# A change to a kernel

A Trainium2 kernel in Tile for eight cores. Each change is traced through the code before it is run; then its result is given, and at the end why.

## The inputs

From the reference program:

~~~python
D_MODEL = 1024
BATCH = 1
SEQ = 2048
DEPTH = 1
HEAD_DIM = 64
A_Q_HEADS = 8
A_KV_HEADS = 2
A_WINDOW = 128
B_GROUPS = ((128, 1), (512, 4), (2048, 16))
B_HEADS_PER_GROUP = 8
A_WIDTH = A_Q_HEADS * HEAD_DIM
B_WIDTH = B_HEADS_PER_GROUP * HEAD_DIM
N_BRANCHES = 2
N_BUCKETS = 32
MAX_DISTANCE = 1024
REL_HEADS = A_Q_HEADS + len(B_GROUPS) * B_HEADS_PER_GROUP
PROJ_SIZES = (A_WIDTH, A_KV_HEADS * HEAD_DIM, A_KV_HEADS * HEAD_DIM,
              len(B_GROUPS) * B_WIDTH, len(B_GROUPS) * B_WIDTH, len(B_GROUPS) * B_WIDTH,
              A_WIDTH, B_WIDTH, N_BRANCHES * D_MODEL)
IN_WIDTH = sum(PROJ_SIZES)
EPS = 1e-6
NEG_INF = -1e30
kernel_name = "hybrid_gated_window_dilated_attention_block"
_drawn_inputs = setup_float32
def setup_float32(seed: int = 0) -> dict:
    key = jax.random.key(0)
    ks = jax.random.split(key, 16)
    f32 = jnp.float32
    x = jax.random.normal(ks[0], (BATCH, SEQ, D_MODEL), f32)
    norm_gain = 1.0 + 0.02 * jax.random.normal(ks[1], (DEPTH, D_MODEL), f32)
    w_in = jax.random.normal(ks[2], (DEPTH, D_MODEL, IN_WIDTH), f32) * D_MODEL ** -0.5
    q_norm_a = 1.0 + 0.02 * jax.random.normal(ks[3], (DEPTH, HEAD_DIM), f32)
    k_norm_a = 1.0 + 0.02 * jax.random.normal(ks[4], (DEPTH, HEAD_DIM), f32)
    q_norm_b = 1.0 + 0.02 * jax.random.normal(ks[5], (DEPTH, HEAD_DIM), f32)
    k_norm_b = 1.0 + 0.02 * jax.random.normal(ks[6], (DEPTH, HEAD_DIM), f32)
    sink_a = 0.5 * jax.random.normal(ks[7], (DEPTH, A_Q_HEADS), f32)
    rel_bias = 0.5 * jax.random.normal(ks[8], (N_BUCKETS, REL_HEADS), f32)
    w_branch_a = jax.random.normal(ks[9], (DEPTH, A_WIDTH, D_MODEL), f32) * A_WIDTH ** -0.5
    w_branch_b = jax.random.normal(ks[10], (DEPTH, B_WIDTH, D_MODEL), f32) * B_WIDTH ** -0.5
    b_merge = 0.1 * jax.random.normal(ks[11], (DEPTH, N_BRANCHES, D_MODEL), f32)
    w_out = jax.random.normal(ks[12], (DEPTH, D_MODEL, D_MODEL), f32) * D_MODEL ** -0.5
    return {"x": x, "norm_gain": norm_gain, "w_in": w_in, "q_norm_a": q_norm_a,
            "k_norm_a": k_norm_a, "q_norm_b": q_norm_b, "k_norm_b": k_norm_b,
            "sink_a": sink_a, "rel_bias": rel_bias, "w_branch_a": w_branch_a,
            "w_branch_b": w_branch_b, "b_merge": b_merge, "w_out": w_out}
def setup_float32(seed=0):
    import zlib
    import numpy as np
    out = dict(_drawn_inputs(seed))
    spreads = {}
    factors = {'norm_gain': 8.0,
     'q_norm_a': 8.0,
     'k_norm_a': 8.0,
     'q_norm_b': 8.0,
     'k_norm_b': 8.0,
     'sink_a': 8.0,
     'rel_bias': 3.027,
     'b_merge': 8.0}
    for name, (base, spread) in spreads.items():
        noise = np.random.default_rng([zlib.crc32(name.encode()), seed]).standard_normal(out[name].shape)
        drawn = base * np.exp(spread * noise) if base else spread * noise
        out[name] = jnp.asarray(drawn.astype(out[name].dtype))
    for name, factor in factors.items():
        out[name] = (out[name] * factor).astype(out[name].dtype)
    return out
def setup_inputs():
    return {k: jnp.asarray(v).astype(jnp.bfloat16) for k, v in setup_float32(0).items()}
~~~

## The kernel

This version passes the check below.

~~~python
import math
import ml_dtypes
import numpy as np
import concourse.bass as bass
from concourse import mybir
from concourse.dve_ops import TENSOR_TENSOR_REDUCE_ADD_MIN
from concourse.kernels.custom_comms.mesh import tile_mesh_alltoall_device
from concourse.libnrt import PhysicalAddress, get_dma_mask_from_physical
from concourse.masks import make_identity
from concourse.replica_groups import logical_to_physical_core_id
F32 = mybir.dt.float32
BF = mybir.dt.bfloat16
FH = mybir.dt.float16
AF = mybir.ActivationFunctionType
OP = mybir.AluOpType
AX = mybir.AxisListType
PSUM = bass.MemoryType.PSUM
DRAM = bass.MemoryType.DRAM
S = 2048
D = 1024
NT = 16
KD = 8
EPS = 1e-6
NEG = -1e30
ALL = [list(range(8))]
DIL = (1, 1, 4, 16)
HALF = (128, 64, 64, 64)
def input_shard_spec():
    return {"sink_a": (None, ("core_a", "core_b", "hbm"))}
def _bucket(rel):
    half = 16
    me = 8
    n = np.abs(rel)
    nf = np.maximum(n, me).astype(np.float32)
    large = me + (
        np.log(nf / np.float32(me)).astype(np.float32)
        / np.float32(math.log(1024 / me))
        * np.float32(half - me)
    ).astype(np.int32)
    large = np.minimum(large, half - 1)
    return (rel > 0).astype(np.int32) * half + np.where(n < me, n, large)
def _onehots():
    oh = np.zeros((33, 4, 512), np.float32)
    j = np.arange(512)
    rel = j - 255
    for g in range(4):
        ok = np.abs(rel) <= HALF[g]
        b = _bucket(rel * DIL[g])
        oh[b[ok], g, j[ok]] = 1.0
        oh[32, g, j[~ok]] = 1.0
    return oh.astype(ml_dtypes.bfloat16)
def kernel(tc, ins, outs):
    nc = tc.nc
    x = ins["x"]
    out = outs[0]
    w_in = ins["w_in"]
    pid = nc.sync.partition_id()
    PE = nc.tensor
    oh_dram = nc.inline_tensor(_onehots(), name="bucket_onehot")
    from contextlib import ExitStack
    with ExitStack() as st:
        cst = st.enter_context(tc.tile_pool(name="cst", bufs=1))
        dram = st.enter_context(tc.tile_pool(name="dram", bufs=1, space=DRAM))
        wk = st.enter_context(tc.tile_pool(name="wk", bufs=2))
        pp = st.enter_context(tc.tile_pool(name="pp", bufs=2, space=PSUM))
        xo = cst.tile([128, 2, D], BF, name="xo")
        po = nc.sync.snap(pid + 0)
        for c in range(4):
            h = c % 2
            nc.sync.dma_start(
                xo[64 * h : 64 * h + 64, c // 2, :],
                x[0, c * 512 : (c + 1) * 512, :].rearrange("(s i) d -> i s d", i=64)[:, bass.ds(po, 1), :].rearrange(
                    "i s d -> i (s d)"))
        rows = cst.tile([32, 128], BF, name="rows")
        nc.vector.memset(rows[:], 0.0)
        nc.sync.dma_start(rows[0:8, :], ins["norm_gain"][0, :].rearrange("(k p) -> k p", p=128))
        wraw = cst.tile([128, KD, 896], BF, name="wraw", tag="w16a")
        kv = (pid >> 2) * 64
        hd = pid * 64
        def load_w(slot, base, o, n):
            o = nc.sync.snap(o)
            for g in range(n):
                nc.sync.dma_start(
                    wraw[:, :, (slot + g) * 64 : (slot + g + 1) * 64],
                    w_in[0, :, base + 512 * g : base + 512 * g + 512][:, bass.ds(o, 64)].rearrange(
                        "(k p) c -> p k c", p=128),
                )
        load_w(0, 0, hd, 1)
        load_w(1, 768, hd, 3)
        load_w(4, 512, kv, 1)
        load_w(5, 2304, hd, 3)
        load_w(8, 640, kv, 1)
        load_w(9, 3840, hd, 3)
        load_w(12, 5376, hd, 2)
        rbh = cst.tile([33, 4], BF, name="rbh")
        nc.vector.memset(rbh[:], NEG)
        nc.sync.dma_start(
            rbh[0:32, :], ins["rel_bias"][:, :].rearrange("b (g h) -> b g h", h=8)[:, :, bass.ds(po, 1)].rearrange(
                "b g h -> b (g h)"))
        oh = cst.tile([33, 4, 512], BF, name="oh", tag="yRA")
        nc.sync.dma_start(oh[:], oh_dram[:, :, :])
        rows2 = cst.tile([32, 128], BF, name="rows2")
        nc.vector.memset(rows2[:], 0.0)
        nc.sync.dma_start(rows2[8:24, :], ins["b_merge"][0].rearrange("g d -> (g d)").rearrange("(k p) -> k p", p=128))
        for col, nm in enumerate(("q_norm_a", "q_norm_b", "k_norm_a", "k_norm_b")):
            nc.sync.dma_start(
                rows2[24 + col : 25 + col, :].rearrange("p (h c) -> p h c", h=2),
                ins[nm][0:1, :].unsqueeze(1).to_broadcast([1, 2, 64]))
        sink_b = cst.tile([128, 1], BF, name="sink_b")
        nc.sync.dma_start(sink_b[:], ins["sink_a"][0:1, 0:1].to_broadcast([128, 1]))
        idf = cst.tile([128, 128], F32, name="idf")
        make_identity(nc, idf[:])
        idb = cst.tile([128, 128], BF, name="idb")
        nc.vector.tensor_copy(idb[:], idf[:])
        idh = cst.tile([128, 128], FH, name="idh")
        nc.vector.tensor_copy(idh[:], idf[:])
        idp = cst.tile([128, 128], BF, name="idp")
        nc.vector.tensor_copy(
            idp[:].rearrange("p (s c i) -> p s c i", s=8, c=4), idf[:].rearrange("p (c s i) -> p s c i", s=8, c=4))
        mhalf = cst.tile([128, 8], F32, name="mhalf")
        nc.gpsimd.memset(mhalf[:], -0.5)
        warm = cst.tile([128, 1], F32, name="warm")
        nc.scalar.activation(warm[:], idf[:, 0:1], AF.Tanh)
        gps = pp.tile([128, 32], BF, name="gps", tag="acc", bufs=1)
        PE.transpose(gps[:], rows[:], idb[0:32, 0:32])
        gain = cst.tile([128, KD], F32, name="gain")
        nc.vector.tensor_copy(gain[:], gps[:, 0:8])
        so = cst.tile([128, 2], F32, name="so")
        ro = cst.tile([128, 2], F32, name="ro")
        hTo = cst.tile([128, 4, 64, KD], FH, name="hTo")
        hT = cst.tile([128, 4, 8, 64 * KD], FH, name="hT", tag="big")
        for j in range(2):
            junk = wk.tile([128, D], BF, name="junk", tag="ptS")
            nc.scalar.activation(junk[:], xo[:, j, :], AF.Square, accum_out=so[:, j : j + 1])
            nc.gpsimd.tensor_scalar(so[:, j : j + 1], so[:, j : j + 1], 1.0 / D, EPS, op0=OP.mult, op1=OP.add)
            nc.gpsimd.tensor_tensor(ro[:, j : j + 1], so[:, j : j + 1], mhalf[:, 0:1], op=OP.pow)
            xh = wk.tile([128, D], FH, name="xh", tag="ptS")
            nc.vector.tensor_scalar_mul(xh[:], xo[:, j, :], ro[:, j : j + 1])
            ps = pp.tile([128, KD, 128], FH, name="xop", tag="tr")
            for k in range(KD):
                PE.transpose(ps[:, k, :], xh[:, k * 128 : (k + 1) * 128], idh[:])
            for h in range(2):
                nc.vector.tensor_tensor(
                    hTo[:, 2 * j + h, :, :].rearrange("p i k -> p k i"), ps[:, :, 64 * h : 64 * h + 64],
                    gain[:].unsqueeze(2).to_broadcast([128, KD, 64]), op=OP.mult)
        with tc.collective(replica_groups=ALL, shared_outs=[hT[:]], sems=4) as cc:
            for c in range(4):
                inc = cc.remote_dma_broadcast_einops(
                    hT[:, c], hTo[:, c].rearrange("p i k -> p (i k)"), remote_sem=cc.sems[c], repeat="R p f -> S p R f")
                cc.wait_inc(cc.sems[c], inc, acquire=[hT[:, c]])
        hTv = hT[:].rearrange("p c r (i k) -> p (c r i) k", k=KD)
        hTov = hTo[:].rearrange("p c i k -> p (c i) k")
        bps = pp.tile([128, 32], BF, name="bps", tag="acc", bufs=1)
        PE.transpose(bps[:], rows2[:], idb[0:32, 0:32])
        cols = cst.tile([128, 32], F32, name="cols")
        nc.vector.tensor_copy(cols[:], bps[:])
        bm = cst.tile([128, 16], F32, name="bm")
        nc.vector.tensor_scalar_mul(bm[:], cols[:, 8:24], 0.5)
        hg = cst.tile([128, 2], F32, name="hg")
        nc.vector.scalar_tensor_tensor(hg[:], cols[:, 24:26], 0.125, cols[:, 26:28], op0=OP.mult, op1=OP.mult)
        sink = cst.tile([128, 1], F32, name="sink")
        nc.vector.tensor_copy(sink[:], sink_b[:])
        kT = cst.tile([128, 2, S], FH, name="kT", tag="kT")
        qz = [cst.tile([128, S], FH, name=f"qz{g}") for g in range(4)]
        for g in range(4):
            lo = 64 if g in (0, 2) else 0
            nc.gpsimd.memset(qz[g][lo : lo + 64, :], 0.0)
        va = cst.tile([128, NT, 66], BF, name="va")
        vs1 = cst.tile([128, 17, 66], BF, name="vs1")
        vs4 = cst.tile([128, 4, 5, 66], BF, name="vs4")
        vs16 = cst.tile([128, 16, 66], BF, name="vs16")
        nc.gpsimd.memset(va[:, :, 64:65], 1.0)
        nc.gpsimd.memset(vs1[:, :, 64:65], 1.0)
        nc.gpsimd.memset(vs4[:, :, :, 64:65], 1.0)
        nc.gpsimd.memset(vs16[:, :, 64:65], 1.0)
        vd = dram.tile([2, S, 64], BF, name="vd")
        sgT = cst.tile([128, 8, 256], BF, name="sgT")
        nd = [cst.tile([128, NT, 66], F32, name=f"nd{g}") for g in range(4)]
        ndd = dram.tile([2, S, 66], F32, name="ndd")
        bias = [None] * 4
        def make_bias(g):
            bsk = dram.tile([128 * 512 + 512], BF, name=f"bsk{g}")
            lhs = wk.tile([33, 128], BF, name="rbrep")
            nc.vector.tensor_copy(lhs[:], rbh[:, g : g + 1].to_broadcast([33, 128]))
            pl = pp.tile([128, 512], F32, name="pl", tag="sc")
            PE.matmul(pl[:], lhs[:], oh[:, g, :], start=True, stop=True)
            lrep = wk.tile([128, 512], BF, name="lrep", tag="sq")
            nc.vector.tensor_copy(lrep[:], pl[:])
            nc.sync.dma_start(bsk[0 : 128 * 512].rearrange("(p j) -> p j", p=128), lrep[:])
            n = 384 if g == 0 else 256
            bt = cst.tile([128, n], BF, name=f"bias{g}")
            c0 = 255 - (128 if g == 0 else 64)
            src = bsk[c0 : c0 + 128 * 511].rearrange("(p j) -> p j", j=511)[:, 0:n]
            nc.sync.dma_start(bt[:], src)
            bias[g] = bt
        qns = {}
        sgs = {}
        def proj_tile(t):
            pq = pp.tile([128, 512], F32, name="pq", tag="pq")
            pv = pp.tile([128, 384], F32, name="pv", tag="pv", bufs=1)
            for k in range(KD):
                lh = hTv[:, t * 128 : (t + 1) * 128, k]
                PE.matmul(pq[:], lh, wraw[:, k, 0:512], start=(k == 0), stop=(k == KD - 1))
                PE.matmul(pv[:], lh, wraw[:, k, 512:896], start=(k == 0), stop=(k == KD - 1))
            vz = wk.tile([128, 6, 64], BF, name="vz", bufs=3)
            nc.scalar.activation(vz[:], pv[:].rearrange("p (h c) -> p h c", c=64), AF.Copy)
            th = wk.tile([128, 2, 64], F32, name="th")
            nc.scalar.activation(th[:], pv[:, 256:384].rearrange("p (h c) -> p h c", c=64), AF.Tanh, scale=0.5)
            sq = wk.tile([128, 512], F32, name="sq")
            nc.scalar.activation(sq[:], pq[:], AF.Square)
            s8 = wk.tile([128, 8], F32, name="s8")
            nc.vector.tensor_reduce(s8[:], sq[:].rearrange("p (h c) -> p h c", c=64), axis=AX.X, op=OP.add)
            nc.gpsimd.tensor_scalar(s8[:], s8[:], 1.0 / 64, EPS, op0=OP.mult, op1=OP.add)
            r8 = wk.tile([128, 8], F32, name="r8")
            nc.gpsimd.tensor_tensor(r8[:], s8[:], mhalf[:, 0:8], op=OP.pow)
            qn = wk.tile([128, 512], FH, name="qn", bufs=4)
            nc.vector.tensor_tensor(
                qn[:].rearrange("p (h c) -> p h c", c=64), pq[:].rearrange("p (h c) -> p h c", c=64),
                r8[:].unsqueeze(2).to_broadcast([128, 8, 64]), op=OP.mult)
            qns[t] = qn
            sg = wk.tile([128, 2, 64], BF, name="sg", bufs=4)
            nc.vector.scalar_tensor_tensor(sg[:], th[:], 1.0, vz[:, 4:6, :], op0=OP.add, op1=OP.mult)
            sgs[t] = sg
            nc.gpsimd.tensor_copy(va[:, t, 0:64], vz[:, 0, :])
            nc.gpsimd.tensor_copy(vs1[(64 if t else 0) : (128 if t else 64), t, 0:64], vz[0:64, 1, :])
            nc.gpsimd.tensor_copy(vs1[0:64, t + 1, 0:64], vz[64:128, 1, :])
            nc.sync.dma_start(
                vd[:, t * 128 : (t + 1) * 128, :].rearrange("g p d -> p g d"), vz[:, 2:4, :])
            if t % 4 == 1:
                c = t // 4
                if c == 0:
                    nc.sync.dma_start(vs4[0:64, :, 0, 0:64], vd[0, 0:256, :].rearrange("(p r) d -> p r d", r=4))
                else:
                    s4 = 512 * c - 256
                    nc.sync.dma_start(
                        vs4[:, :, c, 0:64], vd[0, s4 : s4 + 512, :].rearrange("(p r) d -> p r d", r=4))
            if t == NT - 1:
                nc.sync.dma_start(vs4[0:64, :, 4, 0:64], vd[0, S - 256 : S, :].rearrange("(p r) d -> p r d", r=4))
                nc.sync.dma_start(vs16[:, :, 0:64], vd[1, :, :].rearrange("(p r) d -> p r d", r=16))
        def qk_pair(i):
            cs = slice(i * 256, (i + 1) * 256)
            ps = pp.tile([128, 4, 256], FH, name="qkp", tag="tr")
            for b in range(4):
                for j in range(2):
                    PE.transpose(ps[:, b, j * 128 : (j + 1) * 128], qns[2 * i + j][:, b * 128 : (b + 1) * 128], idh[:])
            nc.vector.tensor_copy(kT[:, :, cs], ps[:, 2:4, :])
            nc.scalar.activation(qz[0][0:64, cs], ps[0:64, 0, :], AF.Copy, scale=hg[0:64, 0:1])
            nc.vector.tensor_scalar_mul(qz[1][64:128, cs], ps[64:128, 0, :], hg[64:128, 1:2])
            nc.scalar.activation(qz[2][0:64, cs], ps[0:64, 1, :], AF.Copy, scale=hg[0:64, 1:2])
            nc.vector.tensor_scalar_mul(qz[3][64:128, cs], ps[64:128, 1, :], hg[64:128, 1:2])
            pst = pp.tile([128, 256], BF, name="sgp", tag="tr")
            for j in range(2):
                PE.transpose(pst[:, j * 128 : (j + 1) * 128], sgs[2 * i + j][:].rearrange("p h c -> p (h c)"), idb[:])
            s0, c = 4 * (i % 2), i // 2
            nc.vector.tensor_scalar_mul(
                sgT[:, s0 : s0 + 4, c * 64 : (c + 1) * 64], pst[:].rearrange("p (s i) -> p s i", i=64), 0.5)
        def a_tile(t):
            k0 = max(0, t - 1)
            k1 = min(NT, t + 2)
            blocks = [((kb - k0) * 128, 128, va[:, kb, 0:65]) for kb in range(k0, k1)]
            return (0, t, qz[0][:, t * 128 : (t + 1) * 128], kT[:, 0, k0 * 128 : k1 * 128],
                    (k1 - k0) * 128, (k0 - t + 1) * 128, blocks)
        def win_tile(g, col, q_ap, k_fn, ln, j, vblk):
            lo = max(0, 128 * j - 64)
            hi = min(ln, 128 * j + 192)
            o = 64 if j == 0 else 128
            blocks = [(0, o, vblk(j, o)), (o, hi - lo - o, vblk(j + 1, hi - lo - o))]
            return (g, col, q_ap, k_fn(lo, hi), hi - lo, lo - (128 * j - 64), blocks)
        def g1_tile(t):
            return win_tile(1, t, qz[1][:, t * 128 : (t + 1) * 128], lambda lo, hi: kT[:, 0, lo:hi], S, t,
                            lambda b, rows: vs1[0:rows, b, 0:65])
        def g4_tile(m):
            j, r = divmod(m, 4)
            k4 = kT[:, 1, :].rearrange("p (n r) -> p r n", r=4)
            q4 = qz[2][:].rearrange("p (n r) -> p r n", r=4)
            return win_tile(2, m, q4[:, r, 128 * j : 128 * (j + 1)], lambda lo, hi: k4[:, r, lo:hi], 512, j,
                            lambda b, rows: vs4[0:rows, r, b, 0:65])
        def g16_tile(r):
            k16 = kT[:, 1, :].rearrange("p (n r) -> p r n", r=16)
            q16 = qz[3][:].rearrange("p (n r) -> p r n", r=16)
            return (3, r, q16[:, r, :], k16[:, r, :], 128, 64, [(0, 128, vs16[:, r, 0:65])])
        def attend(tiles):
            n = len(tiles)
            acc = pp.tile([128, 4, 65], F32, name="acc", tag="acc", bufs=1)
            pt = pp.tile([128, 8, 128], FH, name="ptp", tag="tr")
            bank = None
            probs = []
            for g, col, q_ap, k_ap, nk, b0, blocks in tiles:
                if bank is None or used + nk > 512:
                    bank = pp.tile([128, 512], F32, name="sps", tag="sc")
                    used = 0
                ps = bank[:, used : used + nk]
                used += nk
                PE.matmul(ps, q_ap, k_ap, start=True, stop=True)
                sb = wk.tile([128, 384], F32, name="sb", bufs=4)
                nm = nd[g][:, col, 65:66]
                nc.vector.custom_op(
                    TENSOR_TENSOR_REDUCE_ADD_MIN,
                    out=sb[:, 0:nk], in0=ps, in1=bias[g][:, b0 : b0 + nk],
                    s0=3.0e38, s1=-1.0, accum_out=nm)
                p = wk.tile([128, 384], FH, name="pr", bufs=4)
                nc.scalar.activation(p[:, 0:nk], sb[:, 0:nk], AF.Exp, bias=nm, scale=-1.0)
                probs.append(p)
            nb = 0
            where = []
            for (g, col, q_ap, k_ap, nk, b0, blocks), p in zip(tiles, probs):
                for o, rows, v_ap in blocks:
                    PE.transpose(pt[0:rows, nb, :], p[:, o : o + rows], idh[:])
                    where.append((nb, rows))
                    nb += 1
            ptS = wk.tile([128, 8, 128], FH, name="ptS", bufs=2)
            if all(rows == 128 for _, rows in where):
                nc.vector.tensor_copy(ptS[:, 0:nb, :], pt[:, 0:nb, :])
            else:
                for b, rows in where:
                    nc.vector.tensor_copy(ptS[0:rows, b, :], pt[0:rows, b, :])
            nb = 0
            for i, (g, col, q_ap, k_ap, nk, b0, blocks) in enumerate(tiles):
                for bi, (o, rows, v_ap) in enumerate(blocks):
                    PE.matmul(acc[:, i, :], ptS[0:rows, nb, :], v_ap,
                              start=(bi == 0), stop=(bi == len(blocks) - 1))
                    nb += 1
            gs = [t[0] for t in tiles]
            if all(g == gs[0] for g in gs):
                c0 = tiles[0][1]
                nc.scalar.copy(nd[gs[0]][:, c0 : c0 + n, 0:65], acc[:, 0:n, :])
            else:
                for i, t in enumerate(tiles):
                    nc.scalar.copy(nd[t[0]][:, t[1], 0:65], acc[:, i, :])
        def store_nd(g, c):
            if g == 1:
                d = ndd[0, c * 512 : (c + 1) * 512, :].rearrange("(t p) d -> p t d", p=128)
            else:
                d = ndd[1, c * 512 : (c + 1) * 512, :].rearrange("(p r) d -> p r d", r=4)
            nc.sync.dma_start(d, nd[g][:, 4 * c : 4 * c + 4, :])
        wmg = [None, None]
        def load_wmg(b, tag):
            wmg[b] = cst.tile([128, KD, D], BF, name=f"wmg{b}", tag=tag)
            for i in range(2):
                nc.sync.dma_start(
                    wmg[b][:, :, i * 512 : (i + 1) * 512],
                    w_in[0, :, 6400 + b * D + i * 512 : 6400 + b * D + i * 512 + 512].rearrange(
                        "(k p) c -> p k c", p=128))
        wbr = cst.tile([128, 2, 4, D], BF, name="wbr")
        def load_wbr(b):
            v = ins["w_branch_b" if b else "w_branch_a"][0].rearrange("(u s p) d -> u p s d", u=2, p=64)
            nc.sync.dma_start(wbr[0:64, b], v[b])
            nc.sync.dma_start(wbr[64:128, b], v[1 - b])
        gT = cst.tile([128, 16, 256], FH, name="gT")
        def gate_block(i):
            ps = pp.tile([128, 256], F32, name="mgp", tag="pq")
            for k in range(KD):
                PE.matmul(ps[:], wmg[i // 8][:, k, (i % 8) * 128 : (i % 8 + 1) * 128], hTov[:, :, k],
                          start=(k == 0), stop=(k == KD - 1))
            nc.scalar.activation(gT[:, i, :], ps[:], AF.Tanh, bias=bm[:, i : i + 1], scale=0.5)
        for s in range(NT + 3):
            if s < NT:
                proj_tile(s)
            if s == 0:
                for g in range(4):
                    make_bias(g)
            if s == 3:
                load_wmg(0, "wmg0")
            if s == 6:
                load_wbr(0)
            if s == 9:
                load_wbr(1)
            if s % 2 == 0 and 2 <= s <= NT:
                qk_pair(s // 2 - 1)
            tiles = []
            i = s - 3
            if 0 <= i < NT:
                tiles += [a_tile(i), g1_tile(i)]
            m = s - 8
            if 0 <= m < NT:
                tiles.append(g4_tile(m))
            if tiles:
                attend(tiles)
            if 0 <= i < NT and i % 4 == 3:
                store_nd(1, i // 4)
            if 0 <= m < NT and m % 4 == 3:
                store_nd(2, m // 4)
        load_wmg(1, "big")
        wo = cst.tile([128, KD, D], BF, name="wo", tag="w16a")
        nc.sync.dma_start(wo[:], ins["w_out"][0].rearrange("(k p) c -> p k c", p=128))
        attend([g4_tile(11), g4_tile(12)])
        store_nd(2, 2)
        attend([g4_tile(13), g4_tile(14), g4_tile(15)])
        store_nd(2, 3)
        esk = cst.tile([128, NT], F32, name="esk")
        nc.scalar.activation(esk[:], nd[0][:, :, 65], AF.Exp, bias=sink[:], scale=1.0)
        nc.vector.tensor_tensor(esk[:], esk[:], nd[0][:, :, 64], op=OP.add)
        ca = cst.tile([128, NT], F32, name="ca")
        nc.vector.reciprocal(ca[:], esk[:])
        oa = cst.tile([128, NT, 64], BF, name="oa", tag="qz0")
        nc.gpsimd.tensor_tensor(oa[:], nd[0][:, :, 0:64], ca[:].unsqueeze(2).to_broadcast([128, NT, 64]), op=OP.mult)
        yT = cst.tile([128, 8, 256], BF, name="yT")
        yRA = cst.tile([128, 8, 256], BF, name="yRA", tag="yRA")
        yRB = cst.tile([128, 8, 256], BF, name="yRB")
        for g in range(4):
            attend([g16_tile(r) for r in range(4 * g, 4 * g + 4)])
        for c in range(4):
            yp = pp.tile([128, 512], F32, name="ypa", tag="sc")
            for j in range(4):
                PE.matmul(yp[0:64, j * 128 : (j + 1) * 128], oa[:, 4 * c + j, :], idb[:],
                          start=(j == 0), stop=True, skip_group_check=True)
            o = slice(c * 64, (c + 1) * 64)
            nc.vector.tensor_tensor(
                yT[0:64, :, o], yp[0:64, :].rearrange("p (s i) -> p s i", i=64), sgT[0:64, :, o], op=OP.mult)
        tile_mesh_alltoall_device(tc, yRA[0:64], yT[0:64], replica_groups=ALL)
        nc.scalar.copy(yRA[64:128, 0:4, :], yRA[0:64, 4:8, :])
        l16 = [cst.tile([128, 16, 66], F32, name=f"l16{g}", tag=f"nd{g + 1}") for g in range(2)]
        for g in range(2):
            nc.sync.dma_start(l16[g][:], ndd[g, :, :].rearrange("(p r) d -> p r d", r=16))
        n1, n4, n16 = l16[0], l16[1], nd[3]
        B65 = [128, 16, 65]
        m14 = cst.tile([128, 16], F32, name="m14")
        nc.vector.tensor_tensor(m14[:], n1[:, :, 65], n4[:, :, 65], op=OP.min)
        e2 = cst.tile([128, 2, 16], F32, name="e2")
        nc.vector.tensor_tensor(e2[:, 0], m14[:], n1[:, :, 65], op=OP.subtract)
        nc.vector.tensor_tensor(e2[:, 1], m14[:], n4[:, :, 65], op=OP.subtract)
        nc.scalar.activation(e2[:], e2[:], AF.Exp)
        nc.vector.tensor_tensor(n1[:, :, 0:65], n1[:, :, 0:65], e2[:, 0].unsqueeze(2).to_broadcast(B65), op=OP.mult)
        nc.gpsimd.tensor_tensor(n4[:, :, 0:65], n4[:, :, 0:65], e2[:, 1].unsqueeze(2).to_broadcast(B65), op=OP.mult)
        nc.vector.tensor_tensor(n1[:, :, 0:65], n1[:, :, 0:65], n4[:, :, 0:65], op=OP.add)
        mm = cst.tile([128, 16], F32, name="mm")
        nc.vector.tensor_tensor(mm[:], m14[:], n16[:, :, 65], op=OP.min)
        f2 = cst.tile([128, 2, 16], F32, name="f2")
        nc.vector.tensor_tensor(f2[:, 0], mm[:], m14[:], op=OP.subtract)
        nc.vector.tensor_tensor(f2[:, 1], mm[:], n16[:, :, 65], op=OP.subtract)
        nc.scalar.activation(f2[:], f2[:], AF.Exp)
        dd = cst.tile([128, 2, 16], F32, name="dd")
        nc.vector.tensor_tensor(dd[:, 0], f2[:, 0], n1[:, :, 64], op=OP.mult)
        nc.vector.tensor_tensor(dd[:, 1], f2[:, 1], n16[:, :, 64], op=OP.mult)
        ds = cst.tile([128, 16], F32, name="ds")
        nc.vector.tensor_tensor(ds[:], dd[:, 0], dd[:, 1], op=OP.add)
        nc.vector.reciprocal(ds[:], ds[:])
        nc.vector.tensor_tensor(f2[:], f2[:], ds[:].unsqueeze(1).to_broadcast([128, 2, 16]), op=OP.mult)
        oB = cst.tile([128, 16, 64], BF, name="oB", tag="qz1")
        oC = cst.tile([128, 16, 64], BF, name="oC", tag="qz2")
        yTq = yT[64:128].rearrange("p s (q r) -> p (s q) r", r=16)
        sgTq = sgT[64:128].rearrange("p s (q r) -> p (s q) r", r=16)
        for g in range(4):
            o = slice(4 * g, 4 * g + 4)
            B64 = [128, 4, 64]
            nc.vector.tensor_tensor(oB[:, o], n1[:, o, 0:64], f2[:, 0, o].unsqueeze(2).to_broadcast(B64), op=OP.mult)
            nc.gpsimd.tensor_tensor(oC[:, o], n16[:, o, 0:64], f2[:, 1, o].unsqueeze(2).to_broadcast(B64), op=OP.mult)
            yp = pp.tile([128, 4, 128], F32, name="ypb", tag="sc")
            for j in range(4):
                r = 4 * g + j
                PE.matmul(yp[64:128, j, :], oB[:, r, :], idp[:], start=(j == 0), stop=False, skip_group_check=True)
                PE.matmul(yp[64:128, j, :], oC[:, r, :], idp[:], start=False, stop=True, skip_group_check=True)
            nc.vector.tensor_tensor(
                yTq[:, :, o], yp[64:128].rearrange("p r q -> p q r"), sgTq[:, :, o], op=OP.mult)
        tile_mesh_alltoall_device(tc, yRB[64:128], yT[64:128], replica_groups=ALL)
        for i in range(8):
            gate_block(i)
        taA = cst.tile([128, KD, 256], F32, name="taA")
        for i in range(0, KD, 2):
            pa = pp.tile([128, 2, 256], F32, name="pa", tag="pq")
            for u in range(2):
                for h in range(4):
                    PE.matmul(pa[:, u, :], wbr[:, 0, h, (i + u) * 128 : (i + u + 1) * 128], yRA[:, h, :],
                              start=(h == 0), stop=(h == 3))
            nc.vector.scalar_tensor_tensor(taA[:, i : i + 2], gT[:, i : i + 2, :], 1.0, pa[:], op0=OP.add, op1=OP.mult)
        for i in range(8, 16):
            gate_block(i)
        mT = cst.tile([128, KD, 256], BF, name="mT", tag="kT")
        ob = cst.tile([128, 2, D], BF, name="ob", tag="qz3")
        full = cst.tile([128, 4, 7, 512], BF, name="full", tag="big")
        Pool, SP = mybir.EngineType.Pool, mybir.EngineType.SP
        with tc.collective(replica_groups=ALL, shared_outs=[full[:]], sems=4) as cc:
            cc.wait_entry_barrier(synchronizes=[full[:]])
            for j in range(2):
                js = slice(j * 128, (j + 1) * 128)
                nc.vector.tensor_copy(yRB[0:64, 0:4, js], yRB[64:128, 4:8, js])
                for q in range(2):
                    pb = pp.tile([128, 4, 128], F32, name="pb", tag="tr")
                    for u in range(4):
                        i = 4 * q + u
                        for h in range(4):
                            PE.matmul(pb[:, u, :], wbr[:, 1, h, i * 128 : (i + 1) * 128], yRB[:, h, js],
                                      start=(u == 0 and h == 0), stop=(h == 3), skip_group_check=True)
                    tb = wk.tile([128, 4, 128], F32, name="tb", tag="sq")
                    nc.vector.scalar_tensor_tensor(
                        tb[:], gT[:, 8 + 4 * q : 12 + 4 * q, js], 1.0, pb[:], op0=OP.add, op1=OP.mult)
                    nc.vector.tensor_tensor(mT[:, 4 * q : 4 * q + 4, js], tb[:], taA[:, 4 * q : 4 * q + 4, js], op=OP.add)
                for hf in range(2):
                    cs = slice(hf * 512, (hf + 1) * 512)
                    ps = pp.tile([128, 512], F32, name="op", tag="sc")
                    for k in range(KD):
                        PE.matmul(ps[:], mT[:, k, js], wo[:, k, cs], start=(k == 0), stop=(k == KD - 1))
                    nc.vector.scalar_tensor_tensor(ob[:, j, cs], ps[:], 0.5, xo[:, j, cs], op0=OP.mult, op1=OP.add)
                    n = 2 * j + hf
                    for arm in tc.SwitchCoreId([Pool, SP], n=128):
                        r = arm.logical % 8
                        first = arm.logical - r
                        phys = [logical_to_physical_core_id(first + q, arm.node_id_4) for q in range(8)]
                        masks = [get_dma_mask_from_physical(p, phys[0]) for p in phys]
                        if r:
                            to = PhysicalAddress.from_phys(phys[0])
                            cc.remote_dma(full[:, n, r - 1, :], ob[:, j, cs], remote_sem=cc.sems[n],
                                          pid=to.pnc, routing_id=to.rid, dma_engine_mask=masks[r])
                        else:
                            inc = sum(bin(m).count("1") for m in masks[1:])
                            cc.wait_inc(cc.sems[n], inc, acquire=[full[:, n]])
                            ov = out[0, :, cs].rearrange("(c s i) d -> c i s d", c=4, s=8)
                            for h in range(2):
                                hs = slice(64 * h, 64 * h + 64)
                                nc.sync.dma_start(ov[2 * j + h, :, 0, :], ob[hs, j, cs])
                            for h in range(2):
                                hs = slice(64 * h, 64 * h + 64)
                                nc.sync.dma_start(ov[2 * j + h, :, 1:8, :], full[hs, n])
~~~

## The check

Each version is built for the chip and then run in the instruction-level simulator with its race detector on. The run must end, and the outputs must be finite and agree with the reference within bounds. A version can fail by a data race, a semaphore race, a deadlock, NaN or inf, wrong values, a read of memory that it has not written, or a refusal by the build. The simulator fills memory that was never written with NaN and refuses most reads of bytes that still belong to an earlier tile. Tile gives a tile its slot at its first write; tiles of one tag take their slots in the order in which the code first writes them, while other ready work may be reordered; a deadlock over slots is found when the kernel is built.

## Change 1, to the kernel above

~~~diff
--- before.py
+++ after.py
@@ -54,7 +54,7 @@
     x = ins["x"]
     out = outs[0]
     w_in = ins["w_in"]
-    pid = nc.sync.partition_id()
+    pid = nc.partition_id()
     PE = nc.tensor
     oh_dram = nc.inline_tensor(_onehots(), name="bucket_onehot")
     from contextlib import ExitStack
@@ -77,21 +77,18 @@
         wraw = cst.tile([128, KD, 896], BF, name="wraw", tag="w16a")
         kv = (pid >> 2) * 64
         hd = pid * 64
-        def load_w(slot, base, o, n):
-            o = nc.sync.snap(o)
+        def load_w(eng, slot, base, o, n):
+            o = eng.snap(o)
             for g in range(n):
-                nc.sync.dma_start(
+                eng.dma_start(
                     wraw[:, :, (slot + g) * 64 : (slot + g + 1) * 64],
                     w_in[0, :, base + 512 * g : base + 512 * g + 512][:, bass.ds(o, 64)].rearrange(
                         "(k p) c -> p k c", p=128),
                 )
-        load_w(0, 0, hd, 1)
-        load_w(1, 768, hd, 3)
-        load_w(4, 512, kv, 1)
-        load_w(5, 2304, hd, 3)
-        load_w(8, 640, kv, 1)
-        load_w(9, 3840, hd, 3)
-        load_w(12, 5376, hd, 2)
+        load_w(nc.scalar, 0, 0, hd, 1)
+        load_w(nc.scalar, 1, 768, hd, 3)
+        load_w(nc.scalar, 4, 512, kv, 1)
+        load_w(nc.scalar, 5, 2304, hd, 3)
         rbh = cst.tile([33, 4], BF, name="rbh")
         nc.vector.memset(rbh[:], NEG)
         nc.sync.dma_start(
@@ -143,6 +140,12 @@
                 nc.vector.tensor_tensor(
                     hTo[:, 2 * j + h, :, :].rearrange("p i k -> p k i"), ps[:, :, 64 * h : 64 * h + 64],
                     gain[:].unsqueeze(2).to_broadcast([128, KD, 64]), op=OP.mult)
+        nc.vector.tensor_copy(wraw[:, 0, 512:513], hTo[:, 1, 63, 7:8])
+        for sl in range(9, 14):
+            nc.vector.tensor_copy(wraw[:, 0, sl * 64 : sl * 64 + 1], hTo[:, 1, 63, 7:8])
+        load_w(nc.sync, 8, 640, kv, 1)
+        load_w(nc.sync, 9, 3840, hd, 3)
+        load_w(nc.sync, 12, 5376, hd, 2)
         with tc.collective(replica_groups=ALL, shared_outs=[hT[:]], sems=4) as cc:
             for c in range(4):
                 inc = cc.remote_dma_broadcast_einops(
@@ -195,17 +198,11 @@
             bias[g] = bt
         qns = {}
         sgs = {}
-        def proj_tile(t):
+        def proj_phases(t):
             pq = pp.tile([128, 512], F32, name="pq", tag="pq")
-            pv = pp.tile([128, 384], F32, name="pv", tag="pv", bufs=1)
             for k in range(KD):
                 lh = hTv[:, t * 128 : (t + 1) * 128, k]
                 PE.matmul(pq[:], lh, wraw[:, k, 0:512], start=(k == 0), stop=(k == KD - 1))
-                PE.matmul(pv[:], lh, wraw[:, k, 512:896], start=(k == 0), stop=(k == KD - 1))
-            vz = wk.tile([128, 6, 64], BF, name="vz", bufs=3)
-            nc.scalar.activation(vz[:], pv[:].rearrange("p (h c) -> p h c", c=64), AF.Copy)
-            th = wk.tile([128, 2, 64], F32, name="th")
-            nc.scalar.activation(th[:], pv[:, 256:384].rearrange("p (h c) -> p h c", c=64), AF.Tanh, scale=0.5)
             sq = wk.tile([128, 512], F32, name="sq")
             nc.scalar.activation(sq[:], pq[:], AF.Square)
             s8 = wk.tile([128, 8], F32, name="s8")
@@ -218,6 +215,15 @@
                 qn[:].rearrange("p (h c) -> p h c", c=64), pq[:].rearrange("p (h c) -> p h c", c=64),
                 r8[:].unsqueeze(2).to_broadcast([128, 8, 64]), op=OP.mult)
             qns[t] = qn
+            yield
+            pv = pp.tile([128, 384], F32, name="pv", tag="pv", bufs=1)
+            for k in range(KD):
+                lh = hTv[:, t * 128 : (t + 1) * 128, k]
+                PE.matmul(pv[:], lh, wraw[:, k, 512:896], start=(k == 0), stop=(k == KD - 1))
+            vz = wk.tile([128, 6, 64], BF, name="vz", bufs=3)
+            nc.scalar.activation(vz[:], pv[:].rearrange("p (h c) -> p h c", c=64), AF.Copy)
+            th = wk.tile([128, 2, 64], F32, name="th")
+            nc.scalar.activation(th[:], pv[:, 256:384].rearrange("p (h c) -> p h c", c=64), AF.Tanh, scale=0.5)
             sg = wk.tile([128, 2, 64], BF, name="sg", bufs=4)
             nc.vector.scalar_tensor_tensor(sg[:], th[:], 1.0, vz[:, 4:6, :], op0=OP.add, op1=OP.mult)
             sgs[t] = sg
@@ -237,6 +243,7 @@
             if t == NT - 1:
                 nc.sync.dma_start(vs4[0:64, :, 4, 0:64], vd[0, S - 256 : S, :].rearrange("(p r) d -> p r d", r=4))
                 nc.sync.dma_start(vs16[:, :, 0:64], vd[1, :, :].rearrange("(p r) d -> p r d", r=16))
+            yield
         def qk_pair(i):
             cs = slice(i * 256, (i + 1) * 256)
             ps = pp.tile([128, 4, 256], FH, name="qkp", tag="tr")
@@ -280,9 +287,10 @@
             q16 = qz[3][:].rearrange("p (n r) -> p r n", r=16)
             return (3, r, q16[:, r, :], k16[:, r, :], 128, 64, [(0, 128, vs16[:, r, 0:65])])
         def attend(tiles):
+            for phase in attend_phases(tiles):
+                pass
+        def attend_phases(tiles):
             n = len(tiles)
-            acc = pp.tile([128, 4, 65], F32, name="acc", tag="acc", bufs=1)
-            pt = pp.tile([128, 8, 128], FH, name="ptp", tag="tr")
             bank = None
             probs = []
             for g, col, q_ap, k_ap, nk, b0, blocks in tiles:
@@ -301,6 +309,8 @@
                 p = wk.tile([128, 384], FH, name="pr", bufs=4)
                 nc.scalar.activation(p[:, 0:nk], sb[:, 0:nk], AF.Exp, bias=nm, scale=-1.0)
                 probs.append(p)
+            yield
+            pt = pp.tile([128, 8, 128], FH, name="ptp", tag="tr")
             nb = 0
             where = []
             for (g, col, q_ap, k_ap, nk, b0, blocks), p in zip(tiles, probs):
@@ -314,6 +324,8 @@
             else:
                 for b, rows in where:
                     nc.vector.tensor_copy(ptS[0:rows, b, :], pt[0:rows, b, :])
+            yield
+            acc = pp.tile([128, 4, 65], F32, name="acc", tag="acc", bufs=1)
             nb = 0
             for i, (g, col, q_ap, k_ap, nk, b0, blocks) in enumerate(tiles):
                 for bi, (o, rows, v_ap) in enumerate(blocks):
@@ -327,6 +339,7 @@
             else:
                 for i, t in enumerate(tiles):
                     nc.scalar.copy(nd[t[0]][:, t[1], 0:65], acc[:, i, :])
+            yield
         def store_nd(g, c):
             if g == 1:
                 d = ndd[0, c * 512 : (c + 1) * 512, :].rearrange("(t p) d -> p t d", p=128)
@@ -334,8 +347,11 @@
                 d = ndd[1, c * 512 : (c + 1) * 512, :].rearrange("(p r) d -> p r d", r=4)
             nc.sync.dma_start(d, nd[g][:, 4 * c : 4 * c + 4, :])
         wmg = [None, None]
+        def after_x(dst):
+            nc.gpsimd.tensor_copy(dst, hT[:, 3, 7, 511:512])
         def load_wmg(b, tag):
             wmg[b] = cst.tile([128, KD, D], BF, name=f"wmg{b}", tag=tag)
+            after_x(wmg[b][:, 0, 0:1])
             for i in range(2):
                 nc.sync.dma_start(
                     wmg[b][:, :, i * 512 : (i + 1) * 512],
@@ -344,6 +360,7 @@
         wbr = cst.tile([128, 2, 4, D], BF, name="wbr")
         def load_wbr(b):
             v = ins["w_branch_b" if b else "w_branch_a"][0].rearrange("(u s p) d -> u p s d", u=2, p=64)
+            after_x(wbr[:, b, 0, 0:1])
             nc.sync.dma_start(wbr[0:64, b], v[b])
             nc.sync.dma_start(wbr[64:128, b], v[1 - b])
         gT = cst.tile([128, 16, 256], FH, name="gT")
@@ -353,20 +370,8 @@
                 PE.matmul(ps[:], wmg[i // 8][:, k, (i % 8) * 128 : (i % 8 + 1) * 128], hTov[:, :, k],
                           start=(k == 0), stop=(k == KD - 1))
             nc.scalar.activation(gT[:, i, :], ps[:], AF.Tanh, bias=bm[:, i : i + 1], scale=0.5)
+        proj = [proj_phases(t) for t in range(NT)]
         for s in range(NT + 3):
-            if s < NT:
-                proj_tile(s)
-            if s == 0:
-                for g in range(4):
-                    make_bias(g)
-            if s == 3:
-                load_wmg(0, "wmg0")
-            if s == 6:
-                load_wbr(0)
-            if s == 9:
-                load_wbr(1)
-            if s % 2 == 0 and 2 <= s <= NT:
-                qk_pair(s // 2 - 1)
             tiles = []
             i = s - 3
             if 0 <= i < NT:
@@ -374,8 +379,27 @@
             m = s - 8
             if 0 <= m < NT:
                 tiles.append(g4_tile(m))
-            if tiles:
-                attend(tiles)
+            att = attend_phases(tiles) if tiles else iter(())
+            next(att, None)
+            if s < NT:
+                next(proj[s])
+            if s % 2 == 1 and s >= 3:
+                qk_pair((s - 3) // 2)
+            if s == NT:
+                qk_pair(NT // 2 - 1)
+            next(att, None)
+            if s < NT:
+                next(proj[s])
+            next(att, None)
+            if s == 0:
+                for g in range(4):
+                    make_bias(g)
+            if s == 2:
+                load_wmg(0, "wmg0")
+            if s == 6:
+                load_wbr(0)
+            if s == 9:
+                load_wbr(1)
             if 0 <= i < NT and i % 4 == 3:
                 store_nd(1, i // 4)
             if 0 <= m < NT and m % 4 == 3:
@@ -453,18 +477,16 @@
             nc.vector.tensor_tensor(
                 yTq[:, :, o], yp[64:128].rearrange("p r q -> p q r"), sgTq[:, :, o], op=OP.mult)
         tile_mesh_alltoall_device(tc, yRB[64:128], yT[64:128], replica_groups=ALL)
-        for i in range(8):
+        for i in range(16):
             gate_block(i)
         taA = cst.tile([128, KD, 256], F32, name="taA")
         for i in range(0, KD, 2):
-            pa = pp.tile([128, 2, 256], F32, name="pa", tag="pq")
+            pa = pp.tile([128, 2, 256], F32, name="pa", tag="tr")
             for u in range(2):
                 for h in range(4):
                     PE.matmul(pa[:, u, :], wbr[:, 0, h, (i + u) * 128 : (i + u + 1) * 128], yRA[:, h, :],
                               start=(h == 0), stop=(h == 3))
             nc.vector.scalar_tensor_tensor(taA[:, i : i + 2], gT[:, i : i + 2, :], 1.0, pa[:], op0=OP.add, op1=OP.mult)
-        for i in range(8, 16):
-            gate_block(i)
         mT = cst.tile([128, KD, 256], BF, name="mT", tag="kT")
         ob = cst.tile([128, 2, D], BF, name="ob", tag="qz3")
         full = cst.tile([128, 4, 7, 512], BF, name="full", tag="big")
~~~

### Trace

1. The hunks, in order.
- `pid = nc.partition_id()`: the core id is no longer taken from the sync engine alone.
- `load_w` takes an engine. Slots 0-7 go on the scalar queue. Slots 8-13 go on sync, after six one-column copies from `hTo` into `wraw`.
- `proj_phases`: the `pq` half, a yield, then the `pv` half. Tags `pq`, `pv`, `vz`, `th`, `sg` are kept.
- `attend_phases`: three phases. `pt` (tag `tr`) and `acc` are requested later.
- `after_x(dst)`: a Pool copy from `hT[:, 3, 7, 511:512]`, called in both `load_wmg` and `load_wbr`.
- Main loop: scores first, then projection, `qk_pair` on odd steps, probability transposes, the second projection half, then values.
- Tail: sixteen gate blocks together; `pa` moves to tag `tr`.

2. Weight loads. `eng.snap(o)` is made on the engine that issues the DMA, so scalar holds its own offset. Slots 0-7 cover columns 0-511: slot 0, slots 1-3, slot 4, slots 5-7. The late calls cover 512-575, 576-767 and 768-895. All 896 columns have a writer before the first projection matmul.

3. Column copies. `wraw[:, 0, 512:513]` and columns 576, 640, 704, 768, 832 each fall in one late DMA's destination. The source `hTo[:, 1, 63, 7:8]` was written at j=0, h=1. It is fp16 [128, 1] to bf16 [128, 1] on Vector in SBUF, which is legal. The later DMA overwrites the same bytes, and Tile tracks that write after write. The loads wait and the values end as weights.

4. Projection split. `pq` and `pv` are separate PSUM tiles, each with its own group of eight matmuls, start at k=0 and stop at k=7. The second phase writes `vd` before the reads at t % 4 == 1 and t = 15, as before. `next(proj[s])` is called twice for s < 16, so both halves run. This closes.

5. Attention phases. Does the later `pt` cross another `tr` tile? At one step the writes go `qkp`, `sgp`, `ptp`, and each is consumed by copies traced straight after it, so two slots rotate. `probs` has at most three tiles against bufs=4. `attend` drains the generator, so tail calls still complete.

6. Does each score read follow its `qk_pair`? At s=3, i = 0, so `tiles += [a_tile(i), g1_tile(i)]`. `next(att, None)` runs the matmul on `kT[:, 0, 0:256]` and `qz[0][:, 0:128]`. Only then does `if s % 2 == 1 and s >= 3: qk_pair((s - 3) // 2)` give `qk_pair(0)`, the first write of any part of `kT`. In the old loop `qk_pair(0)` came at s=2. So the first score reads `kT` with no producer, and `qz[0][0:64]` likewise; the memset covered only partitions 64-127.

7. A middle trip: s=8, i=5. `a_tile(5)` needs `kT` blocks 4, 5, 6. Pairs done by then are 0 (s=3), 1 (s=5), 2 (s=7), giving blocks 0-5. Block 6 is missing. Last: s=17 repeats `qk_pair(7)` after s=16 did it; `qns[14]` and `qns[15]` are the last users of their slots, so the same values are written again. The repeat is harmless, but the early reads stand as a fault.

8. The added touch in `load_wmg`. For b=0, `wmg0` has its own tag; the copy waits for `hT` to arrive and writes one bf16 column, which the DMA then overwrites. For `load_wbr`, `wbr` also has its own slot, and `wbr[:, b, 0, 0:1]` is covered by the two loads. Pool reads and writes only SBUF. These three calls close.

9. The fourth call is `load_wmg(1, "big")`. `wmg[1]` is `cst.tile([128, KD, D], BF, name="wmg1", tag="big")`. The earlier holder is `hT = cst.tile([128, 4, 8, 64 * KD], FH, name="hT", tag="big")`, and `cst` has bufs=1. Both are 16 KiB per partition, so they share the one slot. The first write to `wmg[1]` is now `nc.gpsimd.tensor_copy(dst, hT[:, 3, 7, 511:512])`.

10. Can that copy get its slot? The slot of `big` frees when every accessor of `hT` has finished. The copy reads `hT`, so it is one of those accessors. It also is the first write of `wmg1`, which is when `wmg1` takes its slot. The copy waits for the release of `hT`, and the release waits for the copy. No reordering breaks a cycle of one instruction. Before the change, the first write was a DMA from `w_in` that touched nothing of `hT`, so the release could happen.

11. Tail. `pa` on `tr` is [128, 2, 256] fp32, 2 KiB, one bank, consumed by the `taA` write. With `start=(h == 0)` twice in one bank, group u=0 is finished before u=1 starts, so the clearing of written bits, which the Trainium skill's PSUM page says leaves the data, harms nothing. Gate blocks 8-15 read `wmg[1]`, which lies behind the cycle of step 10.

12. Weighing. Two faults hold on every schedule: scores read `kT` before any write (step 6), and the copy into `wmg1` waits on a slot held by its own source (step 10). The slot cycle is found while the kernel is built, before the simulator could reach the unwritten bytes of `kT`. The unwritten read would show as a memory fault only if the build ended. The forecast is a deadlock over the slot of tag `big`, with the early `kT` read as the alternative.

Verdict before the run: it deadlocks (chance of passing: 2 in 100).

### Result

The version deadlocked.

~~~text
concourse.bass_interp.DeadlockException: Deadlock detected!
Tile wmg1_1660 (needed by I-1663, InstDMACopy from kernel.py::356) is waiting for a slot of tag 'big' of pool 'cst' (bufs=1); all of that tag's slots are held by hT_165.
Tile pb_2648 (needed by I-2649, InstMatmult from kernel.py::504) is waiting for a slot of tag 'tr' of pool 'pp' (bufs=2); all of that tag's slots are held by pb_2201, pb_2221.
If the tiles on a line above must be live at the same time, raise bufs= for their tag or give some of them another tag.
Core 0, ins I-1662, InstDMACopy from kernel.py::356 deadlocked waiting for instruction I-1661, InstTensorCopy from kernel.py::351 to complete in instruction I-1662
Core 0, ins I-2074, InstMatmult from kernel.py::370 deadlocked waiting for instruction I-1661, InstTensorCopy from kernel.py::351 to complete in instruction I-2074
Core 0, ins I-2074, InstMatmult from kernel.py::370 deadlocked waiting for instruction I-1662, InstDMACopy from kernel.py::356 to complete in instruction I-2074
Core 0, ins I-2075, InstMatmult from kernel.py::370 deadlocked waiting for instruction I-1662, InstDMACopy from kernel.py::356 to complete in instruction I-2075
Core 0, ins I-2075, InstMatmult from kernel.py::370 deadlocked waiting for instruction I-2074, InstMatmult from kernel.py::370 to start in instruction I-2075
Core 0, ins I-2076, InstMatmult from kernel.py::370 deadlocked waiting for instruction I-2075, InstMatmult from kernel.py::370 to start in instruction I-2076
Core 0, ins I-2078, InstMatmult from kernel.py::370 deadlocked waiting for instruction I-1662, InstDMACo
~~~

## Trying a fix

Step 10 found this: I-1661 is the `after_x` copy, `wmg1_1660` wants tag 'big', and `hT_165` holds it. The `pb` line likely follows, through gate blocks 8-15. Step 6's early `kT` reads are mended too: pair p must be traced before the first scores that read it, those of step 2p + 2 (step 3 for pair 0).

~~~diff
--- before.py
+++ after.py
@@ -352,5 +352,6 @@
         def load_wmg(b, tag):
             wmg[b] = cst.tile([128, KD, D], BF, name=f"wmg{b}", tag=tag)
-            after_x(wmg[b][:, 0, 0:1])
+            if b == 0:
+                after_x(wmg[b][:, 0, 0:1])
             for i in range(2):
                 nc.sync.dma_start(
@@ -384,11 +385,9 @@
             if s < NT:
                 next(proj[s])
-            if s % 2 == 1 and s >= 3:
-                qk_pair((s - 3) // 2)
-            if s == NT:
-                qk_pair(NT // 2 - 1)
             next(att, None)
             if s < NT:
                 next(proj[s])
+            if s % 2 == 1 and s < NT:
+                qk_pair(s // 2)
             next(att, None)
             if s == 0:
~~~

For b=1 the slot of `big` already makes the loads wait for every use of `hT`, so no copy is needed. Pair p now follows both projection halves of tile 2p + 1, at step 2p + 1, and scores first need block s - 2 at step s. Pairs 0-7 each run once. The new `tr` order is `ptp`, `qkp`, `sgp`, each drained by its own copies. A further fault hidden behind the build stop remains possible, but no count or space grows. Chance of passing: 88 in 100.

The patched version passed the check.

The pass confirms that both hunks together clear the check; the patched version was not run on a chip. It cures both faults. The `wmg1` touch goes, but its slot already orders those loads. `qk_pair` no longer sits between the scores and the probability transposes, where the first projection half still stands. Calling it ahead of the scores on even steps is another place. No run tested the `qk_pair` hunk alone.

## Why change 1 failed

A tile gets its slot at its first write, by the check's text. A slot is released when every accessor of its holder has finished, by Tile's release rule. A first write that reads the tile whose slot it must take therefore waits for itself. In the kernel above, the first write of `wmg1` was a load from `w_in`, which reads nothing of `hT`, so `hT` could be released, and `qk_pair` traced before `attend` protected `kT`: a read waits only for writes traced ahead of it.

On a chip. The build stops while the instructions are being ordered, so no program exists and nothing reaches a chip.

The trace in hindsight. The forecast of a deadlock was right. Steps 9 and 10 name the tag and the cycle that decided it.

Step 5 is false where it says "`probs` has at most three tiles". The loop gives three, but each g16 `attend` in the tail gives four; four still fit `bufs=4`.

Step 9 is false where it says "Both are 16 KiB per partition". `hT` is 4 × 8 × 512 × 2 bytes = 32 KiB; `wmg1` is 8 × 1024 × 2 bytes = 16 KiB. They share the slot by tag, not by size.

The early `kT` read of steps 6 and 7 follows from the code, but no run showed it: the build stopped first, and the patched version removed it together with the slot cycle. That version calls `qk_pair(s // 2)` on odd steps, so pair 0 is traced at s=1, ahead of the first scores at s=3.

To carry over. When a touch copy is added to delay a load, check whether its destination must take the slot of the tile it reads, as it must here, where the two share a tag with `bufs=1`. As the new tile's first write, such a copy waits for a release that waits for the copy itself.
